# A change to a kernel

A Trainium2 kernel in Tile for eight cores. Each change is traced through the code before it is run; then its result is given, and at the end why.

## The inputs

From the reference program:

~~~python
D_MODEL = 2048
BATCH = 1
SEQ = 256
DEPTH = 1
MIX_WIDTH = D_MODEL
DA_WIDTH = MIX_WIDTH // 2
RW_WIDTH = MIX_WIDTH - DA_WIDTH
DA_HEADS = 8
DA_V_DIM = DA_WIDTH // DA_HEADS
DA_QK_DIM = DA_V_DIM // 2
RW_HEAD_SIZE = 64
RW_HEADS = RW_WIDTH // RW_HEAD_SIZE
RW_DECAY_LORA = 64
RW_A_LORA = 64
RW_GATE_LORA = 160
IN_COLS = 3 * DA_WIDTH + 3 * RW_WIDTH
Q_BLOCK = 128
N_GROUPS = 4
EXPERTS_PER_GROUP = 8
N_EXPERTS = N_GROUPS * EXPERTS_PER_GROUP
TOP_K_IN_GROUP = 2
D_EXPERT = 512
MOE_BLOCK = 128
NORM_EPS = 1e-6
LN_X_EPS = 64e-5
kernel_name = 'hybrid_diffattn_rwkv7_hmoe'
~~~

The reference program's inputs, by name, type and shape, before any split over the cores:

~~~text
x: bfloat16 [1, 256, 2048]
g_mix: bfloat16 [1, 2048]
w_in: bfloat16 [1, 2048, 6144]
w_out: bfloat16 [1, 2048, 2048]
da_lambda_q1: bfloat16 [1, 64]
da_lambda_k1: bfloat16 [1, 64]
da_lambda_q2: bfloat16 [1, 64]
da_lambda_k2: bfloat16 [1, 64]
da_subln_g: bfloat16 [1, 128]
rw_mu_x: bfloat16 [1, 3, 2048]
rw_mu_rkv: bfloat16 [1, 3, 1024]
rw_w0: bfloat16 [1, 1024]
rw_w1: bfloat16 [1, 2048, 64]
rw_w2: bfloat16 [1, 64, 1024]
rw_a0: bfloat16 [1, 1024]
rw_a1: bfloat16 [1, 2048, 64]
rw_a2: bfloat16 [1, 64, 1024]
rw_g1: bfloat16 [1, 2048, 160]
rw_g2: bfloat16 [1, 160, 1024]
rw_k_k: bfloat16 [1, 1024]
rw_k_a: bfloat16 [1, 1024]
rw_r_k: bfloat16 [1, 16, 64]
rw_ln_w: bfloat16 [1, 1024]
rw_ln_b: bfloat16 [1, 1024]
g_ffn: bfloat16 [1, 2048]
moe_w_group: bfloat16 [1, 2048, 4]
moe_b_group: bfloat16 [1, 4]
moe_w_expert: bfloat16 [1, 2048, 32]
moe_b_expert: bfloat16 [1, 4, 8]
moe_w_gate: bfloat16 [1, 32, 2048, 512]
moe_w_up: bfloat16 [1, 32, 2048, 512]
moe_w_down: bfloat16 [1, 32, 512, 2048]
g_final: bfloat16 [2048]
~~~

## The kernel

This version passes the check below. Parts that the changes do not touch are left out, as marked.

~~~python
import math
import numpy as np
import ml_dtypes
from concourse import mybir
import concourse.bass as bass
from concourse.masks import make_identity
BF = mybir.dt.bfloat16
F32 = mybir.dt.float32
F32R = mybir.dt.float32r
ALU = mybir.AluOpType
ACT = mybir.ActivationFunctionType
AX = mybir.AxisListType
GROUP = [list(range(8))]
DEPSYNC = mybir.DependencyInfo(mybir.DependencyClass.Sync, mybir.DependencyReason.DATA)
LAM_INIT = 0.8 - 0.6 * math.exp(0.0)
CH = 64
def input_shard_spec():
    E = ("core_a", "core_b", "hbm")
    return {
        "w_out": (None, None, E),
        "rw_w1": (None, None, E), "rw_a1": (None, None, E), "rw_g1": (None, None, E),
        "rw_w2": (None, None, E), "rw_a2": (None, None, E), "rw_g2": (None, None, E),
# ... lines 23 to 29 left out
    }
def _consts():
    p = np.arange(128)[:, None]
    f = np.arange(128)[None, :]
    same = (p // 64) == (f // 64)
# ... lines 35 to 53 left out
def kernel(tc, ins, outs):
    nc = tc.nc
    V, S, P, T, D = nc.vector, nc.scalar, nc.gpsimd, nc.tensor, nc.sync
# ... lines 57 to 60 left out
    with tc.sbuf_pool(name="keep", bufs=1) as kp, tc.sbuf_pool(name="ring", bufs=4) as ring:
# ... lines 62 to 65 left out
        def ps(shape=(128, 512), dt=F32, w="A"):
            n = int(np.prod(shape[1:]))
            full = pools[w].tile([128, 512 if dt == F32 else 1024], dt, tag="bank", name="bank")
            ap = full[0:shape[0], 0:n]
            if len(shape) == 3:
                ap = ap.rearrange("p (a b) -> p a b", a=shape[1])
            elif len(shape) == 4:
                ap = ap.rearrange("p (a b c) -> p a b c", a=shape[1], b=shape[2])
            return ap
        idb_t = kp.tile([128, 128], BF, name="idb_t")
        idf_t = kp.tile([128, 128], F32, name="idf_t")
# ... lines 77 to 82 left out
        K = 1024
        R2, R1 = 0, 28 * K
        xt = ep.tile([128, 2, 2048], BF, name="xt", offset=R1)
        for b in range(2):
            D.dma_start(out=xt[:, b], in_=ins["x"][0, b * 128:(b + 1) * 128, :])
        gm = wk.tile([128, 16], BF, name="gm")
        S.dma_start(out=gm[:], in_=ins["g_mix"][0].rearrange("(p k) -> p k", p=128))
        mux = wk.tile([128, 3, 16], BF, name="mux")
        S.dma_start(out=mux[:], in_=ins["rw_mu_x"][0].rearrange("m (p k) -> p m k", p=128))
        lr = ep.tile([128, 16 * 36], BF, name="lr", offset=R1 + 8 * K)
# ... lines 93 to 95 left out
        S.dma_start(out=l_w, in_=ins["rw_w1"][0].rearrange("(p k) c -> p k c", p=128))
        S.dma_start(out=l_a, in_=ins["rw_a1"][0].rearrange("(p k) c -> p k c", p=128))
        S.dma_start(out=l_g, in_=ins["rw_g1"][0].rearrange("(p k) c -> p k c", p=128))
        S.preload_act_table_set("natural_log_exp_and_others")
        win = {q: ep.tile([128, 16, 128], BF, name=f"win{q}", offset=(R1 + K * (22 + 4 * (q - 3)) if q > 2 else R2 + K * (16 + 4 * q))) for q in (3, 4, 5, 0, 1, 2)}
        def load_win(q):
            return D.dma_start(out=win[q][:], in_=ins["w_in"][0].rearrange("(p k) c -> p k c", p=128)[:, :, bass.ds(pid * 128 + 1024 * q, 128)])
        load_win(3)
        cb = kp.tile([128, cb_np.shape[1]], BF, name="cb")
        D.dma_start(out=cb[:], in_=cb_d[:, :])
        load_win(4)
        load_win(5)
        pr = wk.tile([16, 128], BF, name="pr")
        P.memset(pr[:], 0.0)
        def load_pr():
            P.dma_start(out=pr[0:3, :], in_=ins["rw_mu_rkv"][0])
            for i, n in enumerate(("rw_w0", "rw_a0", "rw_k_k", "rw_k_a", "rw_ln_w", "rw_ln_b")):
                P.dma_start(out=pr[3 + i:4 + i, :], in_=ins[n][0:1, :])
            P.dma_start(out=pr[9:10, :], in_=ins["rw_r_k"][0].rearrange("h n -> (h n)").rearrange("(o n) -> o n", o=1))
        w2w = kp.tile([128, 128], BF, name="w2w")
        w2a = kp.tile([128, 128], BF, name="w2a")
        g2 = kp.tile([128, 2, 128], BF, name="g2")
# ... lines 118 to 120 left out
        D.dma_start(out=w2w[0:64, :], in_=ins["rw_w2"][0])
        D.dma_start(out=w2a[64:128, :], in_=ins["rw_a2"][0])
        D.dma_start(out=g2[0:80], in_=ins["rw_g2"][0].rearrange("(p two) c -> p two c", two=2))
# ... lines 124 to 128 left out
        eps_t = kp.tile([128, 6], F32, name="eps_t")
# ... lines 130 to 132 left out
        ones_t = kp.tile([128, 128], F32, name="ones_t")
        V.memset(ones_t[:], 1.0)
        ones = ones_t[:]
        onesb_t = kp.tile([128, 128], BF, name="onesb_t")
        V.memset(onesb_t[:], 1.0)
        onesb = onesb_t[:]
        iot_t = kp.tile([128, 64], F32, name="iot_t")
        P.iota(iot_t[:], pattern=[[1, 64]], base=0, channel_multiplier=0, allow_small_or_imprecise_dtypes=True)
        iot = iot_t[:]
        rev_t = kp.tile([128, 8], F32, name="rev_t")
        V.tensor_scalar(rev_t[:], iot[:, 0:8], -1.0, 8.0, op0=ALU.mult, op1=ALU.add)
        rev8 = rev_t[:]
        estk_t = wk.tile([128, 64], F32, name="estk_t")
        rst_t = wk.tile([128, 4, 64], F32, name="rst_t")
# ... lines 147 to 149 left out
        sc = wk.tile([128, 257], F32, name="sc")
        V.memset(sc[:, 0:1], 0.0)
        raws = [wk.tile([128, 257], F32, name=f"raw{i}") for i in range(3)]
        for t_ in raws:
            V.memset(t_[:, 0:1], 0.0)
        zwa = wk.tile([128, 256], F32, name="zwa")
        zg = wk.tile([128, 2, 256], F32, name="zg")
        V.memset(zg[:], 0.0)
        LW = ep.tile([128, 16, 128], BF, name="LW", offset=R1 + 18 * K)
        P.memset(LW[:, :, 108:128], 0.0)
        ltmp = ep.tile([128, 16, 36], F32, name="ltmp", offset=R1 + 9728)
# ... lines 161 to 166 left out
        AZ, RZ, BZ, KZ, VZ, YZ = (wk.tile([128, 4, 2, CH], F32, name=n) for n in ("AZ", "RZ", "BZ", "KZ", "VZ", "YZ"))
        qz = wk.tile([128, 2, 256], F32, name="qz")
        kd = wk.tile([128, 256], F32, name="kd")
        vt = wk.tile([128, 2, 128], F32, name="vt")
        cfx = wk.tile([128, 3, 128], F32, name="cfx")
        P.tensor_copy(cfx[:, 1:3].rearrange("p a f -> p (a f)"), cb[:, 1280:1536])
        P.tensor_copy(cfx[:, 0], cb[:, 256:384])
        blk1, c1, c2 = cfx[:, 0], cfx[:, 1], cfx[:, 2]
        w2wf, w2af, g2f = (wk.tile(sh, F32, name=n) for n, sh in (("w2wf", [128, 128]), ("w2af", [128, 128]), ("g2f", [128, 2, 128])))
# ... lines 176 to 178 left out
        ENG = mybir.EngineType
        ms = tc.manual_schedule(engines={ENG.PE, ENG.Activation, ENG.DVE, ENG.Pool})
        ms.__enter__()
        gmf = wk.tile([128, 16], F32, name="gmf")
        V.tensor_copy(gmf[:], gm[:])
        XT = ep.tile([128, 16, 2, 256], BF, name="XT", offset=R2)
        ssx = wk.tile([128, 2], F32, name="ssx")
        junk = ep.tile([128, 2048], BF, name="junk", offset=R1 + 14 * K)
        def hilo(k, k4):
            kt = k4 * 4 + k
            S.activation(XT[:, kt, 0, :], pts[k4][:, k, :], ACT.Copy, scale=gmf[:, kt:kt + 1])
            V.scalar_tensor_tensor(XT[:, kt, 1, :], pts[k4][:, k, :], gmf[:, kt:kt + 1], XT[:, kt, 0, :], op0=ALU.mult, op1=ALU.subtract)
        def mm(pp, w, k0, k1):
            for kt in range(k0, k1):
                for hl in range(2):
                    T.matmul(pp, lhsT=w[:, kt, :], rhs=XT[:, kt, hl, :], start=(kt == 0 and hl == 0), stop=(kt == 15 and hl == 1))
# ... lines 195 to 206 left out
        pl = ps((128, 256))
        def mmo(pp, w, i0, i1):
            for i in range(i0, i1):
                kt = ko[i]
                for hl in range(2):
                    T.matmul(pp, lhsT=w[:, kt, :], rhs=XT[:, kt, hl, :], start=(i == 0 and hl == 0), stop=(i == 15 and hl == 1))
# ... lines 213 to 216 left out
        lnx = wk.tile([128, 2], F32, name="lnx")
        rsx = wk.tile([128, 2], F32, name="rsx")
        S.activation(lnx[:], ssx[:], ACT.Ln, bias=eps6, scale=1.0 / 2048)
        S.activation(rsx[:], lnx[:], ACT.Exp, scale=-0.5)
        dg = wk.tile([128, 2, 128], F32, name="dg")
        for b in range(2):
            V.tensor_scalar(dg[:, b, :], idf, rsx[:, b:b + 1], None, op0=ALU.mult)
        V.tensor_tensor(estk_t[:], idf[:, 0:64], idf[:, 64:128], op=ALU.add)
        estk = estk_t[:]
        prb = ps((128, 256))
        T.matmul(prb, lhsT=ones, rhs=dg[:].rearrange("p b c -> p (b c)"), start=True, stop=True)
        rbc = kp.tile([128, 256], F32, name="rbc")
        S.copy(rbc[:], prb)
        ppt = ps((128, 16), BF)
        T.transpose(ppt, pr[:], idb[0:16, 0:16])
        prm = kp.tile([128, 16], F32, name="prm")
        V.tensor_copy(prm[:], ppt)
        c_mu = [prm[:, i:i + 1] for i in range(3)]
        c_w0, c_a0 = prm[:, 3:4], prm[:, 4:5]
        c_kk, c_ka, c_lnw, c_lnb, c_rk = (prm[:, i:i + 1] for i in (5, 6, 7, 8, 9))
        omka = kp.tile([128, 1], F32, name="omka")
        V.tensor_scalar(omka[:], c_ka, -1.0, 1.0, op0=ALU.mult, op1=ALU.add)
        pp1 = ps((128, 256))
        V.tensor_tensor(sc[:, 1:257], pl, rbc[:], op=ALU.mult)
        pz = ps((128, 256))
        T.matmul(pz, lhsT=c1, rhs=sc[:, 1:257], start=True, stop=False)
        T.matmul(pz, lhsT=c2, rhs=sc[:, 0:256], start=False, stop=True)
        mm(pp1, win[4], 0, 16)
        zl = wk.tile([128, 256], F32, name="zl")
        ze = wk.tile([128, 256], F32, name="ze")
        V.tensor_scalar(ze[:], pz, -40.0, None, op0=ALU.max)
        V.tensor_scalar(ze[0:32, :], ze[0:32, :], 2.0, None, op0=ALU.mult)
        S.activation(ze[:], ze[:], ACT.Exp, scale=-1.0)
        S.copy(zl[32:64, :], pz[32:64, :])
        S.activation(ze[:], ze[:], ACT.Ln, bias=one_b)
        S.activation(zl[0:32, :], ze[0:32, :], ACT.Exp, scale=-1.0)
        S.activation(zl[64:96, :], ze[64:96, :], ACT.Exp, scale=-1.0)
        zl_done = V.tensor_scalar(zl[0:32, :], zl[0:32, :], 2.0, -1.0, op0=ALU.mult, op1=ALU.add)
        with tc.collective(replica_groups=GROUP, shared_outs=[zwa[:], zg[:]], sems=1) as cc:
            (recv,) = cc.sems
            inc = 0
            for dst, src in ((zwa[0:64, :], zl[0:8, :]), (zwa[64:128, :], zl[32:40, :]),
                             (zg[0:80, 0, :], zl[64:74, :]), (zg[0:80, 1, :], zl[74:84, :])):
                inc += cc.remote_dma_broadcast_einops(dst, src, remote_sem=recv, repeat="R p f -> S (R p) f")
            cc.wait_inc(recv, inc, acquire=[zwa[:], zg[:]])
        for t_ in (BZ, KZ, VZ, AZ, RZ):
            P.memset(t_[:], 0.0)
        P.memset(qz[:], 0.0)
        P.memset(YZ[:], 0.0)
        tc.add_manual_dep(load_win(1).ins, zl_done.ins.name, DEPSYNC, reason="the broadcast first")
        load_win(2)
        pr2 = wk.tile([4, 128], BF, name="pr2")
        V.memset(pr2[:], 0.0)
        D.dma_start(out=pr2[0:1, :], in_=ins["da_subln_g"][0:1, :])
        D.dma_start(out=pr2[1:3, :], in_=ins["g_ffn"][0].rearrange("(a n) -> a n", a=2))
        lamr = wk.tile([1, 4, 64], BF, name="lamr")
        for i, n in enumerate(("da_lambda_q1", "da_lambda_k1", "da_lambda_q2", "da_lambda_k2")):
            D.dma_start(out=lamr[:, i, :], in_=ins[n][0:1, :])
        alib = wk.tile([128, 256], F32, name="alib")
        D.dma_start(out=alib[:], in_=al_d[bass.ds(pid, 1)].rearrange("o p f -> (o p) f"))
        wo = kp.tile([128, 16, 256], BF, name="wo")
        D.dma_start(out=wo[:], in_=ins["w_out"][0].rearrange("(k p) c -> p k c", p=128))
        xs = kp.tile([128, 2, 256], BF, name="xs")
        D.dma_start(out=xs[:], in_=ins["x"][0].rearrange("(b p) c -> p b c", p=128)[:, :, bass.ds(pid * 256, 256)])
        wr = kp.tile([128, 2, 36], BF, name="wr")
        D.dma_start(out=wr[:, :, 0:4], in_=ins["moe_w_group"][0].rearrange("(a p) g -> p a g", p=128))
        D.dma_start(out=wr[:, :, 4:36], in_=ins["moe_w_expert"][0].rearrange("(a p) g -> p a g", p=128))
        grow = kp.tile([1, 512], BF, name="grow")
        D.dma_start(out=grow[:, 0:256], in_=ins["g_ffn"][0:1, :])
        D.dma_start(out=grow[:, 256:512], in_=ins["g_final"].rearrange("(o n) -> o n", o=1))
        brow = kp.tile([1, 36], BF, name="brow")
        D.dma_start(out=brow[:, 0:4], in_=ins["moe_b_group"][0:1, :])
        D.dma_start(out=brow[:, 4:36], in_=ins["moe_b_expert"][0].rearrange("g e -> (g e)").rearrange("(o n) -> o n", o=1))
        wdmas = []
        def load_piece(kind, e, pool):
            if kind == "d":
                w = pool.tile([128, 8192], BF, tag="w", name="w").rearrange("p (k c) -> p k c", k=4)
                src = ins["moe_w_down"][0, e].rearrange("(k p) c -> p k c", p=128)
                parts = [(w[:, q], src[:, q]) for q in range(4)]
            else:
                w = pool.tile([128, 8192], BF, tag="w", name="w").rearrange("p (k c) -> p k c", k=16)
                src = ins["moe_w_gate" if kind == "g" else "moe_w_up"][0, e].rearrange("(k p) c -> p k c", p=128)
                parts = [(w[:, 4 * q:4 * q + 4], src[:, 4 * q:4 * q + 4]) for q in range(4)]
            for o, i in parts:
                dm = D.dma_start(out=o, in_=i)
                if len(wdmas) >= 2:
                    tc.add_manual_dep(dm.ins, wdmas[-2].ins.name, DEPSYNC, reason="pace")
                wdmas.append(dm)
            return w
        wseq = {}
# ... lines 307 to 311 left out
        NRING = 4
        for o in order[:NRING]:
            wseq[o] = load_piece(*o, ring)
        def shifted(i, pp):
            raw = raws[i]
            V.tensor_tensor(raw[:, 1:257], pp, rbc[:], op=ALU.mult)
            df = wk.tile([128, 256], F32, name="df")
            V.tensor_tensor(df[:], raw[:, 0:256], raw[:, 1:257], op=ALU.subtract)
            o = wk.tile([128, 256], F32, name=f"rkv{i}")
            V.scalar_tensor_tensor(o[:], df[:], c_mu[i], raw[:, 1:257], op0=ALU.mult, op1=ALU.add)
            return o
        r_ = shifted(0, pr0)
        k_ = shifted(1, pp1)
        pp2 = ps((128, 256))
        mm(pp2, win[5], 0, 3)
        wk0 = wk
        wk = ep
        moff = [R1]
        m2off = [R2]
        def wt(name, shape=(128, 256), dt=F32, at=None):
            nb = int(np.prod(shape[1:])) * (2 if dt == BF else 4)
            nb = (nb + 31) // 32 * 32
            o = moff[0] if at is None else at
            if at is None:
                moff[0] += nb
            return wk.tile(list(shape), dt, name=name, offset=o)
        def wt2(name, shape=(128, 256), dt=F32):
            nb = (int(np.prod(shape[1:])) * (2 if dt == BF else 4) + 31) // 32 * 32
            m2off[0] += nb
            return wk.tile(list(shape), dt, name=name, offset=m2off[0] - nb)
        da = {}
        def da_steps():
            pq = ps((128, 256), w="D")
            for i in range(8):
                mm(pq, win[0], 2 * i, 2 * i + 2)
                yield
            for j in range(2):
                V.tensor_tensor(qz[64 * j:64 * j + 64, j, :], pq[64 * j:64 * j + 64, :], rbc[64 * j:64 * j + 64, :], op=ALU.mult)
            pk = ps((128, 256), w="D")
            for i in range(8):
                mm(pk, win[1], 2 * i, 2 * i + 2)
                yield
            V.tensor_tensor(kd[:], pk, rbc[:], op=ALU.mult)
            pv = ps((128, 2, 128), w="D")
            for b in range(2):
                for kt in range(16):
                    for hl in range(2):
                        T.matmul(pv[:, b], lhsT=XT[:, kt, hl, b * 128:(b + 1) * 128], rhs=win[2][:, kt, :], start=(kt == 0 and hl == 0), stop=(kt == 15 and hl == 1))
                    if kt % 4 == 3:
                        yield
            for b in range(2):
                V.tensor_scalar(vt[:, b], pv[:, b], rsx[:, b:b + 1], None, op0=ALU.mult)
            lam4 = wk0.tile([1, 2, 64], F32, name="lam4")
            V.tensor_tensor(lam4[:], lamr[:, 0::2, :], lamr[:, 1::2, :], op=ALU.mult)
            lams = wk0.tile([1, 2], F32, name="lams")
            V.tensor_reduce(lams[:], lam4[:], axis=AX.X, op=ALU.add)
            S.activation(lams[:], lams[:], ACT.Exp)
            lamn = wk0.tile([1, 1], F32, name="lamn")
            V.tensor_tensor(lamn[:], lams[:, 1:2], lams[:, 0:1], op=ALU.subtract)
            V.tensor_scalar(lamn[:], lamn[:], -LAM_INIT, None, op0=ALU.add)
            ppt2 = ps((128, 4), BF, w="D")
            T.transpose(ppt2, pr2[:], idb[0:4, 0:4])
            prm2 = kp.tile([128, 4], F32, name="prm2")
            V.tensor_copy(prm2[:], ppt2)
            da["prm2"] = prm2
            plm = ps((128, 1), w="D")
            T.matmul(plm, lhsT=ones[0:1, :], rhs=lamn[:], start=True, stop=True)
            nlam = wk0.tile([128, 1], F32, name="nlam")
            V.tensor_copy(nlam[:], plm)
            csub = wk0.tile([128, 1], F32, name="csub")
            V.tensor_scalar(csub[:], prm2[:, 0:1], 1.0 - LAM_INIT, None, op0=ALU.mult)
            yield
            aT = wt("aT", (128, 2, 256), at=da_off + 6144)
            smt = [wt(f"sm{qb}", (128, 2, 256), at=da_off + 2048 + 2048 * qb) for qb in range(2)]
            for qb in (1, 0):
                nk = 128 * (qb + 1)
                sm = smt[qb]
                mx = wk0.tile([128, 2], F32, name=f"mx{qb}")
                zz = wk0.tile([128, 2], F32, name=f"zz{qb}")
                for j in range(2):
                    psc = ps((128, 256), w="D")
                    T.matmul(psc[:, 0:nk], lhsT=qz[:, j, qb * 128:(qb + 1) * 128], rhs=kd[:, 0:nk], start=True, stop=True)
                    V.scalar_tensor_tensor(sm[:, j, 0:nk], psc[:, 0:nk], 0.125, alib[:, 256 - nk:256], op0=ALU.mult, op1=ALU.add)
                V.tensor_reduce(mx[:], sm[:, :, 0:nk], axis=AX.X, op=ALU.max, negate=True)
                for j in range(2):
                    S.activation(sm[:, j, 0:nk], sm[:, j, 0:nk], ACT.Exp, bias=mx[:, j:j + 1], accum_out=zz[:, j:j + 1])
                V.reciprocal(zz[:], zz[:])
                V.tensor_tensor(zz[:, 1:2], zz[:, 1:2], nlam[:], op=ALU.mult)
                V.tensor_scalar(sm[:, 0, 0:nk], sm[:, 0, 0:nk], zz[:, 0:1], None, op0=ALU.mult)
                V.scalar_tensor_tensor(sm[:, 0, 0:nk], sm[:, 1, 0:nk], zz[:, 1:2], sm[:, 0, 0:nk], op0=ALU.mult, op1=ALU.add)
                yield
            for qb in (1, 0):
                for kb in range(qb + 1):
                    pt = ps((128, 128), w="D")
                    T.transpose(pt, smt[qb][:, 0, kb * 128:(kb + 1) * 128], idf)
                    S.copy(aT[:, kb, qb * 128:(qb + 1) * 128], pt)
                yield
            po = ps((128, 256), w="D")
            T.matmul(po[:, 0:128], lhsT=vt[:, 0], rhs=aT[:, 0, 0:128], start=True, stop=True)
            T.matmul(po[:, 128:256], lhsT=vt[:, 0], rhs=aT[:, 0, 128:256], start=True, stop=False)
            T.matmul(po[:, 128:256], lhsT=vt[:, 1], rhs=aT[:, 1, 128:256], start=False, stop=True)
            oda, osq = wt("oda", at=da_off + 8192), wt("osq", at=da_off + 10240)
            S.copy(oda[:], po)
            V.tensor_tensor(osq[:], oda[:], oda[:], op=ALU.mult)
            yield
            pos = ps((128, 256), w="D")
            T.matmul(pos, lhsT=ones, rhs=osq[:], start=True, stop=True)
            S.activation(osq[:], pos, ACT.Ln, bias=eps6, scale=1.0 / 128)
            S.activation(osq[:], osq[:], ACT.Exp, scale=-0.5)
            V.scalar_tensor_tensor(oda[:], oda[:], csub[:], osq[:], op0=ALU.mult, op1=ALU.mult)
            odh = wk0.tile([128, 2, 256], BF, name="odh")
            S.copy(odh[:, 0], oda[:])
            V.tensor_tensor(odh[:, 1], oda[:], odh[:, 0], op=ALU.subtract)
            da["odh"] = odh
            OD = wt2("OD", (128, 8, 2, 256), BF)
            da["OD"] = OD
            with tc.collective(replica_groups=GROUP, shared_outs=[OD[:]], sems=1) as cc:
                (recv,) = cc.sems
                inc = cc.remote_dma_broadcast_einops(OD[:].rearrange("p r a f -> p r (a f)"), odh[:].rearrange("p a f -> p (a f)"),
                                                     remote_sem=recv, repeat="R p f -> S p R f")
                cc.wait_inc(recv, inc, acquire=[OD[:]])
            yield
        steps = da_steps()
        def fill(n):
            for _ in range(n):
                next(steps, None)
        kk, sq, rn = wt("kk"), wt("sq"), wt("rn")
        S.activation(sq[:], k_[:], ACT.Square, scale=c_kk)
        mm(pp2, win[5], 3, 7)
        pss = ps((128, 256))
        T.matmul(pss, lhsT=blk1, rhs=sq[:], start=True, stop=True)
        V.tensor_scalar(rn[:], pss, 1e-24, None, op0=ALU.max)
        S.activation(rn[:], rn[:], ACT.Ln)
        S.activation(rn[:], rn[:], ACT.Exp, scale=-0.5)
        V.scalar_tensor_tensor(kk[:], k_[:], c_kk, rn[:], op0=ALU.mult, op1=ALU.mult)
        mm(pp2, win[5], 7, 10)
        pwa = ps((128, 2, 256))
        T.matmul(pwa[:, 0], lhsT=w2wf[:], rhs=zwa[:], start=True, stop=True)
# ... lines 450 to 463 left out
        V.scalar_tensor_tensor(kke[:], kk[:], -1.0, e1[:], op0=ALU.mult, op1=ALU.mult)
        k2, bv = wt("k2"), wt("bv")
        P.tensor_tensor(bv[:], kk[:], av[:], op=ALU.mult)
        V.tensor_scalar(k2[:], av[:], c_ka, omka[:], op0=ALU.mult, op1=ALU.add)
        P.tensor_tensor(k2[:], k2[:], k_[:], op=ALU.mult)
        S.activation(ecl[:], cl[:], ACT.Exp)
        S.activation(encl[:], cl[:], ACT.Exp, scale=-1.0)
        def c4(ap):
            return ap.rearrange("p (c s) -> p c s", c=4)
        def f2(ap):
            return ap.rearrange("p h s -> p (h s)")
        hsl = [slice(0, 64), slice(64, 128)]
        AR = wt("AR", (128, 4, 2, CH))
        V.tensor_tensor(AR[:, :, 0], c4(kke[:]), c4(ecl[:]), op=ALU.mult)
        for h, sl in enumerate(hsl):
            V.tensor_tensor(BZ[sl, :, h, :], c4(bv[sl, :]), c4(encl[sl, :]), op=ALU.mult)
        V.tensor_tensor(AR[:, :, 1], c4(r_[:]), c4(ecl[:]), op=ALU.mult)
        for h, sl in enumerate(hsl):
            P.tensor_tensor(KZ[sl, :, h, :], c4(k2[sl, :]), c4(encl[sl, :]), op=ALU.mult)
        mm(pp2, win[5], 10, 16)
        v_ = shifted(2, pp2)
        fill(7)
        RBT, AKT, RKT = wt("RBT", (128, 4, 128)), wt("AKT", (128, 4, 128)), wt("RKT", (128, 4, 128))
        pB, pK = ps((128, 4, 2, 64)), ps((128, 4, 2, 64))
        def products(zt, pp):
            for c in range(4):
                T.matmul(pp[:, c].rearrange("p a t -> p (a t)"), lhsT=f2(zt[:, c]), rhs=AR[:, c].rearrange("p a t -> p (a t)"), start=True, stop=True)
        products(BZ, pB)
        def expand(eng, dst, src, mask, cs=slice(0, 4)):
            n = cs.stop - cs.start
            return eng.tensor_tensor(dst.rearrange("p c (h t) -> p c h t", h=2), src[:, cs].unsqueeze(2).to_broadcast([128, n, 2, 64]),
                                     mask.rearrange("p (h t) -> p h t", h=2).unsqueeze(1).to_broadcast([128, n, 2, 64]), op=ALU.mult)
        lev_off = moff[0]
        NTc = wt("NTc", (128, 4, 64))
        ntl = [wt(f"ntl{i}", (128, 4, 128), F32R if i else F32) for i in range(6)]
        expand(V, ntl[0][:], pB[:, :, 0], m_lev[0])
        S.copy(NTc[:], pB[:, :, 0])
        expand(V, ntl[1][:], pB[:, :, 0], m_lev[1])
        DG = wt("DG", (128, 4, 128), at=da_off)
        for i in range(2, 6):
            expand(P, ntl[i][:], NTc, m_lev[i])
        for c in range(4):
            P.tensor_scalar(DG[:, c], idf, ecl[:, 64 * c + 63:64 * c + 64], None, op0=ALU.mult)
        fill(1)
        products(KZ, pK)
        for h, sl in enumerate(hsl):
            S.copy(VZ[sl, :, h, :], c4(v_[sl, :]))
            S.copy(AZ[sl, :, h, :], AR[sl, :, 0])
            S.copy(RZ[sl, :, h, :], AR[sl, :, 1])
        idbc = idb.unsqueeze(1).to_broadcast([128, 2, 128])
        st = []
        for hf in range(2):
            cs = slice(2 * hf, 2 * hf + 2)
            TT = wt(f"TT0_{hf}", (128, 2, 128), F32R)
# ... lines 518 to 521 left out
            TM = wt(f"TM0_{hf}", (128, 2, 128), F32R)
            V.tensor_tensor(TM[:], pt, idbc, op=ALU.add)
            st.append([TT, TM])
        WW = [wt(f"WW{hf}", (128, 2, 128), F32R) for hf in range(2)]
        TTn = [wt(f"TT1_{hf}", (128, 2, 128), F32R) for hf in range(2)]
        TMn = [wt(f"TM1_{hf}", (128, 2, 128), F32R) for hf in range(2)]
        TTL = wt("TTL", (128, 4, 128))
        BT, KT = wt("BT", (128, 4, 128)), wt("KT", (128, 4, 128))
        XX, Vt = wt("XX", (128, 4, 192)), wt("Vt", (128, 4, 64), at=R1 + 2 * K)
        def side_dve(i):
            if i < 4:
                pp, a, dst = ((pK, 0, AKT), (pB, 1, RBT), (pK, 1, RKT))[i - 1]
                expand(V, dst[:], pp[:, :, a], m_si if a else m_su)
        def side(i):
            if i == 1:
                pvt = ps((128, 4, 64))
                for c in range(4):
                    T.matmul(pvt[:, c], lhsT=f2(VZ[:, c]), rhs=estk, start=True, stop=True)
                S.copy(Vt[:], pvt)
            elif i in (2, 3, 4):
                src, dst = ((AZ, XX[:, :, 64:192]), (BZ, BT[:]), (KZ, KT[:]))[i - 2]
                pt = ps((128, 4, 128))
                for c in range(4):
                    if src is AZ:
                        T.transpose(pt[:, c], f2(src[:, c]), idf)
                    else:
                        T.matmul(pt[:, c], lhsT=f2(src[:, c]), rhs=DG[:, c], start=True, stop=True)
                S.copy(dst, pt)
            if i == 2:
                pak = ps((128, 4, 64))
                for c in range(4):
                    T.matmul(pak[:, c], lhsT=AKT[:, c], rhs=Vt[:, c], start=True, stop=True)
                S.copy(XX[:, :, 0:64], pak)
        for i in range(1, 6):
            last = i == 5
            for hf in range(2):
# ... lines 558 to 560 left out
                V.tensor_tensor(WW[hf][:], pwm, idbc, op=ALU.add)
            fill(1)
            side_dve(i)
            for hf in range(2):
                TT, TM = st[hf]
                W = WW[hf]
# ... lines 567 to 569 left out
                if last:
                    (S.copy if hf else V.tensor_copy)(TTL[:, 2 * hf:2 * hf + 2], pt2)
                    continue
                pt1 = ps((128, 2, 128))
                for c in range(2):
                    T.matmul(pt1[:, c], lhsT=TT[:, c], rhs=W[:, c], start=True, stop=True)
                S.copy(TMn[hf][:], pt1)
                (S.copy if hf else V.tensor_copy)(TTn[hf][:], pt2)
                st[hf] = [TTn[hf], TMn[hf]]
                TTn[hf], TMn[hf] = TT, TM
            side(i)
            fill(2 if i < 5 else 1)
        fill(1)
        bo = sq
        bnv, gt = wt2("bnv"), wt2("gt")
        V.scalar_tensor_tensor(bo[:], k2[:], c_rk, r_[:], op0=ALU.mult, op1=ALU.mult)
        CG, AH, Bc = wt2("CG", (128, 4, 192)), wt2("AH", (128, 4, 256)), wt2("Bc", (128, 4, 64))
        Ss = [wt2(f"Ss{c}", (128, 64)) for c in range(3)]
        Yt = wt2("Yt", (128, 4, 64))
        for c in range(4):
            pcg = ps((128, 192))
            T.matmul(pcg, lhsT=TTL[:, c], rhs=XX[:, c], start=True, stop=True)
            (V.tensor_copy if c % 2 else S.copy)(CG[:, c], pcg)
        fill(1)
        pbo = ps((128, 256))
        T.matmul(pbo, lhsT=blk1, rhs=bo[:], start=True, stop=True)
        V.tensor_tensor(bnv[:], pbo, v_[:], op=ALU.mult)
        P.tensor_scalar(bnv[:], bnv[:], c_lnb, None, op0=ALU.add)
        for c in range(4):
            if c < 3:
                pb = ps((128, 64))
                T.matmul(pb, lhsT=KT[:, c], rhs=Vt[:, c], start=True, stop=False)
                T.matmul(pb, lhsT=BT[:, c], rhs=CG[:, c, 0:64], start=False, stop=True)
                S.copy((Bc[:, c] if c else Ss[0][:]), pb)
            if c:
                pah = ps((128, 2, 128))
                if c < 3:
                    T.matmul(pah[:, 0], lhsT=CG[:, c, 64:192], rhs=BT[:, c], start=True, stop=True)
                T.matmul(pah[:, 1], lhsT=CG[:, c, 64:192], rhs=RBT[:, c], start=True, stop=True)
                if c < 3:
                    V.tensor_tensor(AH[:, c, 0:128], pah[:, 0], DG[:, c], op=ALU.add)
                V.tensor_tensor(AH[:, c, 128:256], pah[:, 1], f2(RZ[:, c]), op=ALU.add)
        fill(2)
        for c in range(1, 3):
            pS = ps((128, 64))
            T.matmul(pS, lhsT=AH[:, c, 0:128], rhs=Ss[c - 1][:], start=True, stop=True)
            V.tensor_tensor(Ss[c][:], pS, Bc[:, c], op=ALU.add)
            if c == 1:
                pg = ps((128, 256))
                for q in range(2):
                    T.matmul(pg, lhsT=g2f[:, q], rhs=zg[:, q], start=(q == 0), stop=(q == 1))
                S.copy(gt[:], pg)
        for c in range(4):
            py = ps((128, 64))
            T.matmul(py, lhsT=RKT[:, c], rhs=Vt[:, c], start=True, stop=False)
            T.matmul(py, lhsT=RBT[:, c], rhs=CG[:, c, 0:64], start=False, stop=(c == 0))
            if c:
                T.matmul(py, lhsT=AH[:, c, 128:256], rhs=Ss[c - 1][:], start=False, stop=True)
            S.copy(Yt[:, c], py)
        fill(2)
        mn, vr = wt2("mn", (128, 4)), wt2("vr", (128, 4))
        yc, y2 = wt2("yc", (128, 4, 64)), wt2("y2", (128, 4, 64))
        V.tensor_reduce(mn[:], Yt[:], axis=AX.X, op=ALU.add)
        V.scalar_tensor_tensor(yc[:], mn[:].unsqueeze(2).to_broadcast([128, 4, 64]), -1.0 / 64, Yt[:], op0=ALU.mult, op1=ALU.add)
        V.tensor_tensor(y2[:], yc[:], yc[:], op=ALU.mult)
        V.tensor_reduce(vr[:], y2[:], axis=AX.X, op=ALU.add)
        S.activation(vr[:], vr[:], ACT.Ln, bias=eps_ln, scale=1.0 / 64)
        S.activation(vr[:], vr[:], ACT.Exp, scale=-0.5)
        for h, sl in enumerate(hsl):
            V.tensor_tensor(YZ[sl, :, h, :], yc[sl], vr[sl].unsqueeze(2).to_broadcast([64, 4, 64]), op=ALU.mult)
        fill(100)
        pyc = ps((128, 4, 64))
        for c in range(4):
            T.matmul(pyc[:, c], lhsT=f2(YZ[:, c]), rhs=estk, start=True, stop=True)
        orw, orh = wt2("orw"), wt2("orh", (128, 2, 256), BF)
        V.scalar_tensor_tensor(orw[:], pyc.rearrange("p c s -> p (c s)"), c_lnw, bnv[:], op0=ALU.mult, op1=ALU.add)
        V.tensor_tensor(orw[:], orw[:], gt[:], op=ALU.mult)
        S.copy(orh[:, 0], orw[:])
        V.tensor_tensor(orh[:, 1], orw[:], orh[:, 0], op=ALU.subtract)
        odh = da["odh"]
        ms.__exit__(None, None, None)
        OD = da["OD"]
        OR = wt("OR", (128, 8, 2, 256), BF, at=lev_off)
        with tc.collective(replica_groups=GROUP, shared_outs=[OR[:]], sems=1) as cc:
            (recv,) = cc.sems
            inc = cc.remote_dma_broadcast_einops(OR[:].rearrange("p r a f -> p r (a f)"), orh[:].rearrange("p a f -> p (a f)"),
                                                 remote_sem=recv, repeat="R p f -> S p R f")
            cc.wait_inc(recv, inc, acquire=[OR[:]])
        phs = [ps((128, 256), w="D") for b in range(2)]
        for src, i0 in ((OD, 0), (OR, 8)):
            for b in range(2):
                for i in range(8):
                    for hl in range(2):
                        T.matmul(phs[b], lhsT=src[:, i, hl, b * 128:(b + 1) * 128], rhs=wo[:, i0 + i, :],
                                 start=(i0 == 0 and i == 0 and hl == 0), stop=(i0 == 8 and i == 7 and hl == 1))
        hs = kp.tile([128, 2, 256], F32, name="hs")
        for b in range(2):
            V.tensor_tensor(hs[:, b], phs[b], xs[:, b], op=ALU.add)
        mid_cm.__exit__(None, None, None)
        wk_cm.__exit__(None, None, None)
        pD_cm.__exit__(None, None, None)
        pA_cm.__exit__(None, None, None)
        late_cm = tc.sbuf_pool(name="late", bufs=1, reuse_waits="tile")
        ring2_cm = tc.sbuf_pool(name="ring2", bufs=3, reuse_waits="tile")
        wk = late_cm.__enter__()
        def wt(name, shape=(128, 256), dt=F32):
            return wk.tile(list(shape), dt, name=name)
# ... lines 677 to 684 left out
        T.matmul(pgr, lhsT=onesb[0:1, :], rhs=grow[:], start=True, stop=True)
        gbc = kp.tile([128, 2, 256], F32, name="gbc")
        S.copy(gbc[:].rearrange("p a f -> p (a f)"), pgr)
        pbr = ps((128, 36))
        T.matmul(pbr, lhsT=onesb[0:1, :], rhs=brow[:], start=True, stop=True)
        bbc = kp.tile([128, 36], F32, name="bbc")
        S.copy(bbc[:], pbr)
        wrf = kp.tile([128, 2, 36], F32, name="wrf")
        for a in range(2):
            V.tensor_scalar(wrf[:, a], wr[:, a], da["prm2"][:, 1 + a:2 + a], None, op0=ALU.mult)
        pht = ps((128, 2, 2, 128))
        for b in range(2):
            for a in range(2):
                T.transpose(pht[:, a, b], hs[:, b, a * 128:(a + 1) * 128], idf)
        hT = wk.tile([128, 2, 256], F32, name="hT")
        S.copy(hT[:], pht.rearrange("p a b c -> p a (b c)"))
        lgs = wk.tile([128, 2, 37], F32, name="lgs")
        plg = ps((128, 2, 36))
# ... lines 703 to 706 left out
        hsq = wk.tile([128, 256], F32, name="hsq")
        for b in range(2):
            S.activation(hsq[:], hs[:, b], ACT.Square, accum_out=lgs[:, b, 36:37])
        hg = wk.tile([128, 2, 256], BF, name="hg")
        P.tensor_tensor(hg[:], hs[:], gbc[:, 0].unsqueeze(1).to_broadcast([128, 2, 256]), op=ALU.mult)
        LG = wk.tile([128, 8, 74], F32, name="LG")
        HA = wk.tile([128, 8, 512], BF, name="HA", tag="b8a")
        with tc.collective(replica_groups=GROUP, shared_outs=[LG[:]], sems=1) as cc:
            (recv,) = cc.sems
            inc = cc.remote_dma_broadcast_einops(LG[:], lgs[:].rearrange("p b f -> p (b f)"), remote_sem=recv, repeat="R p f -> S p R f")
            cc.wait_inc(recv, inc, acquire=[LG[:]])
        with tc.collective(replica_groups=GROUP, shared_outs=[HA[:]], sems=1) as cc:
            (recv,) = cc.sems
            inc = cc.remote_dma_broadcast_einops(HA[:], hg[:].rearrange("p b f -> p (b f)"), remote_sem=recv, repeat="R p f -> S p R f")
            cc.wait_inc(recv, inc, acquire=[HA[:]])
        lg = wt("lg", (128, 2, 37))
        V.tensor_reduce(lg[:].rearrange("p b f -> p (b f)"), LG[:].rearrange("p r f -> p f r"), axis=AX.X, op=ALU.add)
        rst2 = wt("rst2", (128, 2))
        S.activation(rst2[:].unsqueeze(2), lg[:, :, 36:37], ACT.Ln, bias=eps6, scale=1.0 / 2048)
        S.activation(rst2[:], rst2[:], ACT.Exp, scale=-0.5)
        le = wt("le", (128, 2, 36))
        for b in range(2):
            V.scalar_tensor_tensor(le[:, b], lg[:, b, 0:36], rst2[:, b:b + 1], bbc[:], op0=ALU.mult, op1=ALU.add)
        def bc(ap, n):
            return ap.unsqueeze(2).to_broadcast([128, 2, n])
        def first_argmax(x, n, nm):
            m, eq, m2 = wt(f"{nm}m", (128, 2)), wt(f"{nm}e", (128, 2, n)), wt(f"{nm}m2", (128, 2))
            V.tensor_reduce(m[:], x, axis=AX.X, op=ALU.max)
            V.tensor_tensor(eq[:], x, bc(m[:], n), op=ALU.is_equal)
            V.tensor_tensor(eq[:], eq[:], rev8[:, 0:n].unsqueeze(1).to_broadcast([128, 2, n]), op=ALU.mult)
            V.tensor_reduce(m2[:], eq[:], axis=AX.X, op=ALU.max)
            V.tensor_tensor(eq[:], eq[:], bc(m2[:], n), op=ALU.is_equal)
            return m, eq
# ... lines 740 to 743 left out
        zg4 = wt("zg4", (128, 2))
        V.tensor_reduce(zg4[:], ex4[:], axis=AX.X, op=ALU.add)
        sel = wt("sel", (128, 2, 8))
        selt = wt("selt", (128, 2, 8))
        for g in range(4):
            V.tensor_tensor((sel if g == 0 else selt)[:], le[:, :, 4 + 8 * g:12 + 8 * g], ohg[:, :, g:g + 1].to_broadcast([128, 2, 8]), op=ALU.mult)
            if g:
                V.tensor_tensor(sel[:], sel[:], selt[:], op=ALU.add)
# ... lines 752 to 778 left out
        T.matmul(prk[:, 0], lhsT=m_rank, rhs=Olb[:, 0], start=True, stop=True)
        T.matmul(prk[:, 1], lhsT=m_rank, rhs=Olb[:, 1], start=True, stop=False)
        T.matmul(prk[:, 1], lhsT=onesb, rhs=Olb[:, 0], start=False, stop=True)
        rk = wt("rk", (128, 2, 4))
        V.tensor_scalar(rk[:], Ol[:], -1000.0, 1000.0, op0=ALU.mult, op1=ALU.add)
        V.tensor_tensor(rk[:], rk[:], prk, op=ALU.add)
        Pg = wk.tile([128, 2, 4, 64], BF, name="Pg")
        Pw = wk.tile([128, 2, 4, 64], BF, name="Pw")
# ... lines 787 to 790 left out
        PT_ = wk.tile([128, 2, 256], BF, name="PT_")
        ppw = ps((128, 2, 2, 128), BF)
        for pr_ in range(2):
            for b in range(2):
                T.transpose(ppw[:, pr_, b], Pw[:, b, 2 * pr_:2 * pr_ + 2].rearrange("p e s -> p (e s)"), idb)
        S.copy(PT_[:], ppw.rearrange("p a b c -> p a (b c)"))
        XE = wk.tile([128, 16, 256], BF, name="XE", tag="b8b")
        for k2_ in range(8):
# ... lines 799 to 807 left out
        HD = wk.tile([128, 4, 4, 128], BF, name="HD")
        P.memset(HD[:], 0.0)
        DN = wk.tile([128, 2, 2048], BF, name="DN", tag="b8c")
        for pr_ in range(2):
            for e in (2 * pr_, 2 * pr_ + 1):
# ... lines 813 to 818 left out
                sg = wk.tile([128, 4, 64], F32, name=f"sg{e % 2}")
# ... lines 820 to 834 left out
        MO = wk.tile([128, 8, 2, 256], BF, name="MO")
# ... lines 836 to 841 left out
        MR = wk.tile([128, 8, 512], BF, name="MR", tag="b8c")
        with tc.collective(replica_groups=GROUP, shared_outs=[MR[:]], sems=1) as cc:
            (recv,) = cc.sems
            inc = cc.remote_dma_broadcast_einops(MR[:], MO[:].rearrange("p s b f -> p s (b f)"), remote_sem=recv, rearrange="R p S f -> S p R f")
            cc.wait_inc(recv, inc, acquire=[MR[:]])
        pf = ps((128, 2, 256))
        for r in range(8):
            T.matmul(pf.rearrange("p b f -> p (b f)"), lhsT=idb, rhs=MR[:, r], start=(r == 0), stop=(r == 7))
        yf = wk.tile([128, 2, 256], F32, name="yf")
        V.tensor_tensor(yf[:], pf, hs[:], op=ALU.add)
        fin = wk.tile([128, 260], F32, name="fin")
# ... lines 853 to 855 left out
        FA = wk.tile([128, 8, 258], F32, name="FA", tag="b8b")
        with tc.collective(replica_groups=GROUP, shared_outs=[FA[:]], sems=1) as cc:
            (recv,) = cc.sems
            inc = cc.remote_dma_broadcast_einops(FA[:], fin[:, 0:258], remote_sem=recv, repeat="R p f -> S p R f")
            cc.wait_inc(recv, inc, acquire=[FA[:]])
        fs = wt("fs", (128, 2))
        V.tensor_reduce(fs[:], FA[:, :, 256:258].rearrange("p r f -> p f r"), axis=AX.X, op=ALU.add)
        S.activation(fs[:], fs[:], ACT.Ln, bias=eps6, scale=1.0 / 2048)
        S.activation(fs[:], fs[:], ACT.Exp, scale=-0.5)
        OUT = wk.tile([128, 2, 8, 256], BF, name="OUT", tag="b8a")
# ... lines 866 to 876 left out
~~~

## The check

Each version is built for the chip and then run in the instruction-level simulator with its race detector on. The run must end, and the outputs must be finite and agree with the reference within bounds. A version can fail by a data race, a semaphore race, a deadlock, NaN or inf, wrong values, a read of memory that it has not written, or a refusal by the build. The simulator fills memory that was never written with NaN and refuses most reads of bytes that still belong to an earlier tile. Tile gives a tile its slot at its first write; tiles of one tag take their slots in the order in which the code first writes them, while other ready work may be reordered; a deadlock over slots is found when the kernel is built.

## Change 1, to the kernel above

~~~diff
--- before.py
+++ after.py
@@ -352,15 +352,6 @@
                 mm(pk, win[1], 2 * i, 2 * i + 2)
                 yield
             V.tensor_tensor(kd[:], pk, rbc[:], op=ALU.mult)
-            pv = ps((128, 2, 128), w="D")
-            for b in range(2):
-                for kt in range(16):
-                    for hl in range(2):
-                        T.matmul(pv[:, b], lhsT=XT[:, kt, hl, b * 128:(b + 1) * 128], rhs=win[2][:, kt, :], start=(kt == 0 and hl == 0), stop=(kt == 15 and hl == 1))
-                    if kt % 4 == 3:
-                        yield
-            for b in range(2):
-                V.tensor_scalar(vt[:, b], pv[:, b], rsx[:, b:b + 1], None, op0=ALU.mult)
             lam4 = wk0.tile([1, 2, 64], F32, name="lam4")
             V.tensor_tensor(lam4[:], lamr[:, 0::2, :], lamr[:, 1::2, :], op=ALU.mult)
             lams = wk0.tile([1, 2], F32, name="lams")
@@ -400,6 +391,15 @@
                 V.tensor_scalar(sm[:, 0, 0:nk], sm[:, 0, 0:nk], zz[:, 0:1], None, op0=ALU.mult)
                 V.scalar_tensor_tensor(sm[:, 0, 0:nk], sm[:, 1, 0:nk], zz[:, 1:2], sm[:, 0, 0:nk], op0=ALU.mult, op1=ALU.add)
                 yield
+            pv = ps((128, 2, 128), w="D")
+            for b in range(2):
+                for kt in range(16):
+                    for hl in range(2):
+                        T.matmul(pv[:, b], lhsT=XT[:, kt, hl, b * 128:(b + 1) * 128], rhs=win[2][:, kt, :], start=(kt == 0 and hl == 0), stop=(kt == 15 and hl == 1))
+                    if kt % 4 == 3:
+                        yield
+            for b in range(2):
+                V.tensor_scalar(vt[:, b], pv[:, b], rsx[:, b:b + 1], None, op0=ALU.mult)
             for qb in (1, 0):
                 for kb in range(qb + 1):
                     pt = ps((128, 128), w="D")
@@ -423,13 +423,6 @@
             S.copy(odh[:, 0], oda[:])
             V.tensor_tensor(odh[:, 1], oda[:], odh[:, 0], op=ALU.subtract)
             da["odh"] = odh
-            OD = wt2("OD", (128, 8, 2, 256), BF)
-            da["OD"] = OD
-            with tc.collective(replica_groups=GROUP, shared_outs=[OD[:]], sems=1) as cc:
-                (recv,) = cc.sems
-                inc = cc.remote_dma_broadcast_einops(OD[:].rearrange("p r a f -> p r (a f)"), odh[:].rearrange("p a f -> p (a f)"),
-                                                     remote_sem=recv, repeat="R p f -> S p R f")
-                cc.wait_inc(recv, inc, acquire=[OD[:]])
             yield
         steps = da_steps()
         def fill(n):
@@ -578,29 +571,22 @@
                 st[hf] = [TTn[hf], TMn[hf]]
                 TTn[hf], TMn[hf] = TT, TM
             side(i)
-            fill(2 if i < 5 else 1)
-        fill(1)
-        bo = sq
-        bnv, gt = wt2("bnv"), wt2("gt")
-        V.scalar_tensor_tensor(bo[:], k2[:], c_rk, r_[:], op0=ALU.mult, op1=ALU.mult)
+            fill(1)
+        m2off[0] = R2 + 16 * K
         CG, AH, Bc = wt2("CG", (128, 4, 192)), wt2("AH", (128, 4, 256)), wt2("Bc", (128, 4, 64))
-        Ss = [wt2(f"Ss{c}", (128, 64)) for c in range(3)]
-        Yt = wt2("Yt", (128, 4, 64))
+        m2off[0] = R2
         for c in range(4):
             pcg = ps((128, 192))
             T.matmul(pcg, lhsT=TTL[:, c], rhs=XX[:, c], start=True, stop=True)
             (V.tensor_copy if c % 2 else S.copy)(CG[:, c], pcg)
-        fill(1)
-        pbo = ps((128, 256))
-        T.matmul(pbo, lhsT=blk1, rhs=bo[:], start=True, stop=True)
-        V.tensor_tensor(bnv[:], pbo, v_[:], op=ALU.mult)
-        P.tensor_scalar(bnv[:], bnv[:], c_lnb, None, op0=ALU.add)
+        fill(2)
+        Sb = wt("Sb", (128, 64), at=R1)
         for c in range(4):
             if c < 3:
                 pb = ps((128, 64))
                 T.matmul(pb, lhsT=KT[:, c], rhs=Vt[:, c], start=True, stop=False)
                 T.matmul(pb, lhsT=BT[:, c], rhs=CG[:, c, 0:64], start=False, stop=True)
-                S.copy((Bc[:, c] if c else Ss[0][:]), pb)
+                S.copy((Bc[:, c] if c else Sb[:]), pb)
             if c:
                 pah = ps((128, 2, 128))
                 if c < 3:
@@ -609,35 +595,47 @@
                 if c < 3:
                     V.tensor_tensor(AH[:, c, 0:128], pah[:, 0], DG[:, c], op=ALU.add)
                 V.tensor_tensor(AH[:, c, 128:256], pah[:, 1], f2(RZ[:, c]), op=ALU.add)
-        fill(2)
+        fill(6)
+        bo = sq
+        bnv, gt = wt2("bnv"), wt2("gt")
+        V.scalar_tensor_tensor(bo[:], k2[:], c_rk, r_[:], op0=ALU.mult, op1=ALU.mult)
+        Ss = [Sb] + [wt2(f"Ss{c}", (128, 64)) for c in (1, 2)]
+        Yt = wt2("Yt", (128, 4, 64))
+        pys = []
+        def y_first(c):
+            py = ps((128, 64), w="A" if c < 2 else "D")
+            T.matmul(py, lhsT=RKT[:, c], rhs=Vt[:, c], start=True, stop=False)
+            T.matmul(py, lhsT=RBT[:, c], rhs=CG[:, c, 0:64], start=False, stop=(c == 0))
+            pys.append(py)
         for c in range(1, 3):
             pS = ps((128, 64))
             T.matmul(pS, lhsT=AH[:, c, 0:128], rhs=Ss[c - 1][:], start=True, stop=True)
             V.tensor_tensor(Ss[c][:], pS, Bc[:, c], op=ALU.add)
-            if c == 1:
-                pg = ps((128, 256))
-                for q in range(2):
-                    T.matmul(pg, lhsT=g2f[:, q], rhs=zg[:, q], start=(q == 0), stop=(q == 1))
-                S.copy(gt[:], pg)
+            y_first(2 * c - 2)
+            y_first(2 * c - 1)
         for c in range(4):
-            py = ps((128, 64))
-            T.matmul(py, lhsT=RKT[:, c], rhs=Vt[:, c], start=True, stop=False)
-            T.matmul(py, lhsT=RBT[:, c], rhs=CG[:, c, 0:64], start=False, stop=(c == 0))
             if c:
-                T.matmul(py, lhsT=AH[:, c, 128:256], rhs=Ss[c - 1][:], start=False, stop=True)
-            S.copy(Yt[:, c], py)
-        fill(2)
+                T.matmul(pys[c], lhsT=AH[:, c, 128:256], rhs=Ss[c - 1][:], start=False, stop=True)
+            (V.tensor_copy if c % 2 else S.copy)(Yt[:, c], pys[c])
+        pbo = ps((128, 256))
+        T.matmul(pbo, lhsT=blk1, rhs=bo[:], start=True, stop=True)
+        pg = ps((128, 256))
+        for q in range(2):
+            T.matmul(pg, lhsT=g2f[:, q], rhs=zg[:, q], start=(q == 0), stop=(q == 1))
+        S.copy(gt[:], pg)
         mn, vr = wt2("mn", (128, 4)), wt2("vr", (128, 4))
         yc, y2 = wt2("yc", (128, 4, 64)), wt2("y2", (128, 4, 64))
         V.tensor_reduce(mn[:], Yt[:], axis=AX.X, op=ALU.add)
         V.scalar_tensor_tensor(yc[:], mn[:].unsqueeze(2).to_broadcast([128, 4, 64]), -1.0 / 64, Yt[:], op0=ALU.mult, op1=ALU.add)
-        V.tensor_tensor(y2[:], yc[:], yc[:], op=ALU.mult)
-        V.tensor_reduce(vr[:], y2[:], axis=AX.X, op=ALU.add)
+        for c in range(4):
+            S.activation(y2[:, c], yc[:, c], ACT.Square, accum_out=vr[:, c:c + 1])
+        V.tensor_tensor(bnv[:], pbo, v_[:], op=ALU.mult)
         S.activation(vr[:], vr[:], ACT.Ln, bias=eps_ln, scale=1.0 / 64)
         S.activation(vr[:], vr[:], ACT.Exp, scale=-0.5)
+        P.tensor_scalar(bnv[:], bnv[:], c_lnb, None, op0=ALU.add)
+        fill(3)
         for h, sl in enumerate(hsl):
             V.tensor_tensor(YZ[sl, :, h, :], yc[sl], vr[sl].unsqueeze(2).to_broadcast([64, 4, 64]), op=ALU.mult)
-        fill(100)
         pyc = ps((128, 4, 64))
         for c in range(4):
             T.matmul(pyc[:, c], lhsT=f2(YZ[:, c]), rhs=estk, start=True, stop=True)
@@ -646,22 +644,28 @@
         V.tensor_tensor(orw[:], orw[:], gt[:], op=ALU.mult)
         S.copy(orh[:, 0], orw[:])
         V.tensor_tensor(orh[:, 1], orw[:], orh[:, 0], op=ALU.subtract)
-        odh = da["odh"]
-        ms.__exit__(None, None, None)
-        OD = da["OD"]
         OR = wt("OR", (128, 8, 2, 256), BF, at=lev_off)
         with tc.collective(replica_groups=GROUP, shared_outs=[OR[:]], sems=1) as cc:
             (recv,) = cc.sems
             inc = cc.remote_dma_broadcast_einops(OR[:].rearrange("p r a f -> p r (a f)"), orh[:].rearrange("p a f -> p (a f)"),
                                                  remote_sem=recv, repeat="R p f -> S p R f")
+            fill(100)
             cc.wait_inc(recv, inc, acquire=[OR[:]])
+        OD = wt2("OD", (128, 8, 2, 256), BF)
+        odh = da["odh"]
+        with tc.collective(replica_groups=GROUP, shared_outs=[OD[:]], sems=1) as cc:
+            (recv,) = cc.sems
+            inc = cc.remote_dma_broadcast_einops(OD[:].rearrange("p r a f -> p r (a f)"), odh[:].rearrange("p a f -> p (a f)"),
+                                                 remote_sem=recv, repeat="R p f -> S p R f")
+            cc.wait_inc(recv, inc, acquire=[OD[:]])
+        ms.__exit__(None, None, None)
         phs = [ps((128, 256), w="D") for b in range(2)]
-        for src, i0 in ((OD, 0), (OR, 8)):
+        for src, i0 in ((OR, 8), (OD, 0)):
             for b in range(2):
                 for i in range(8):
                     for hl in range(2):
                         T.matmul(phs[b], lhsT=src[:, i, hl, b * 128:(b + 1) * 128], rhs=wo[:, i0 + i, :],
-                                 start=(i0 == 0 and i == 0 and hl == 0), stop=(i0 == 8 and i == 7 and hl == 1))
+                                 start=(i0 == 8 and i == 0 and hl == 0), stop=(i0 == 0 and i == 7 and hl == 1))
         hs = kp.tile([128, 2, 256], F32, name="hs")
         for b in range(2):
             V.tensor_tensor(hs[:, b], phs[b], xs[:, b], op=ALU.add)
~~~

### Trace

1. Hunks in order.
 - H1/H2: the `pv` block (D bank, reads `XT`, `win[2]`, writes `vt`) moves behind the score loops.
 - H3: `OD` and its collective leave `da_steps`.
 - H4: the loop tail becomes `fill(1)`; `CG`, `AH`, `Bc` go to R2+16K; `m2off` returns to R2; `Ss[0]` becomes `Sb` at R1; `fill(2)`.
 - H5: `fill(6)`; `bnv`, `gt`, `Ss[1..2]`, `Yt` at R2; `y_first` opens four PSUM groups, two in A and two in D; `pbo`, `pg` move; the square goes to ScalarE; `fill(3)`.
 - H6: `OR` collective with `fill(100)` inside, then the `OD` collective; `ms.__exit__` later; `phs` order OR, then OD.

2. Yields of the new generator. `pq` gives 1-8 and `pk` 9-16. The lambda part gives 17. The score loops give 18 and 19. `pv` gives 20-27 (b=0: 20-23, b=1: 24-27). Transposes give 28 and 29, `po` 30, `odh` 31. The last four kt of `pv` run in resume 27, and `vt` is written in resume 28.

3. Printed resumes: `fill(7)` makes 7 and `fill(1)` 8. Five trips of two make 18. `fill(2)` makes 20 and `fill(6)` 26. Any fill in the left-out lines 450-463 adds x. The gaps 518-521, 558-560 and 567-569 are just long enough for the PSUM tile and the matmuls that the printed lines around them need, in 518-521 together with the write of `TT`, but they are not printed. On the printed lines, at `bnv, gt = wt2(...)` the generator stands at yield 26, with kt 12-15 of b=1 still to come.

4. Does the old code force x>0? Old resumes before `CG`: 8+5+9+1 = 23, and old `pv` ended at 24. The first `CG` copy went into R2+2K, inside `XT`. It would wait for `XT`'s last reader, a matmul later in the PE stream. Between them stand only the `pcg` matmuls, which read `TTL` and `XX`, not `CG`. PE can therefore reach the last `pv` matmuls if A has banks for the `pcg` tiles, and the copy then goes. So the old code can pass with x=0, and its constant proves nothing about x.

5. Bytes. `XT` is 16*2*256*2 = 16384 bytes at 0..16K. `win[0]`, `win[1]` are 16K..24K and `win[2]` 24K..28K. `CG` 3072 + `AH` 4096 + `Bc` 1024 = 8192, so exactly 16K..24K. The readers of `win[0]` and `win[1]` end at resume 16, before the writes at 18. `win[2]` is untouched. That closes.

6. The R2 tiles. `bnv` is 0..1K, `gt` 1K..2K, `Ss1` 2048..2304, `Ss2` to 2560, `Yt` to 3584. All lie in `XT`. The first write in trace order is `V.tensor_tensor(Ss[c][:], pS, Bc[:, c], ...)` at c=1. `bo` is `sq` in R1 and does not count.

7. Is `XT` released there? With x=0, resume 27 is in `fill(3)`, after the y section. The PE order under `manual_schedule` is `pS` (c=1), `y_first(0)`, `y_first(1)`, `pS` (c=2) with `rhs=Ss[c - 1][:]`, and only much later `rhs=win[2][:, kt, :]` for kt 12-15. The VectorE write of `Ss[1]` needs `XT`'s place, hence those last matmuls. The second `pS` matmul needs `Ss[1]` and stands in front of them. The Trainium skill says MATMULs start and complete in program order. That is a cycle. Unlike step 4, a PE instruction between the two reads the blocked tile.

8. What if x=1? Resume 27 then ends inside `fill(6)` and `XT` is free. But `vt`, the reader of `pv`, falls in `fill(3)`, so `pv` still owns a D bank. `y_first(2)` and `y_first(3)` take two more. With two D banks `py` for c=3 waits for `pv`, and `pv` waits for a VectorE instruction behind `(V.tensor_copy if c % 2 else S.copy)(Yt[:, c], pys[c])` at c=3, again a cycle. With three banks it runs. The D count is left out; `phs` shows at least two. With x≥2 both cycles vanish.

9. `Sb` at R1 takes 256 bytes of `kk`, whose printed readers (`kke`, `bv`) are long past. `Vt` at R1+2K is clear of it, and so is `bo` at R1+1K. This closes.

10. PSUM flags. Each `py` has a bank of its own, with `start=True` on its first matmul. For c=0 `stop=(c == 0)` ends the group; the others are closed with `AH`. `pys` is appended in the order 0,1,2,3 and indexed by c. No group clears another's bits.

11. `S.activation(y2[:, c], yc[:, c], ACT.Square, accum_out=vr[:, c:c + 1])` covers 64 elements per call, the same sum as the old reduce. `Ln` reads `vr` behind it, and Tile orders that. `bnv` gets its product on VectorE and then the Pool add in SBUF, so Pool touches no PSUM.

12. `smt` is now written at resume 18, near the end of the level loop, while `TT`/`TM` are live. `da_off` is in a left-out line. `DG` lives at `da_off` through the loop, but the 2K..6K span is not shown. This stays open and adds no verdict.

13. `OD`: 1024+1024+512+1024+64+2048+1024+1024 = 7744, plus 8192 = 15936, below `CG` at 16384. `XT` is dead by then. `da["odh"]` is set by `fill(100)` before its read. The `OD` collective has its own `recv` and wait. `fill(100)` sits between the OR send and its wait and does not touch `OR`; its matmuls need nothing from that wait.

14. `phs`: start at i0=8, i=0, hl=0; stop at i0=0, i=7, hl=1. `wo[:, i0 + i, :]` still pairs OR with 8..15 and OD with 0..7. Values hold.

15. Forecast: the serious finding is the resume count. On the printed fills, `Ss[1]` asks for `XT`'s bytes one resume before the last `pv` matmuls, and the second `pS` matmul blocks PE ahead of them, on every schedule. One hidden fill would move the trouble to the D banks; two would clear both. A deadlock found at the build is the likeliest result; the doubt is the hidden fill count and, after it, the D bank count.

Verdict before the run: it deadlocks (chance of passing: 30 in 100).

### Result

The version deadlocked.

~~~text
concourse.bass_interp.DeadlockException: Deadlock detected!
Tile Ss1_1017 (needed by I-1022, InstTensorTensor from kernel.py::613) is waiting for a slot of tag 'offset=2048 bytes=256 bufs=1 align_bytes=32' of pool 'mid' (bufs=1); live tiles on the bytes of that tag's free slots: XT_231.
Tile Yt_1019 (needed by I-1038, InstTensorCopy from kernel.py::619) is waiting for a slot of tag 'offset=2560 bytes=1024 bufs=1 align_bytes=32' of pool 'mid' (bufs=1); live tiles on the bytes of that tag's free slots: XT_231.
If tiles on the same bytes must be live at the same time, give one of them other bytes, for example with offset= or a larger ring window.
Core 0, ins I-1030, InstMatmult from kernel.py::612 deadlocked waiting for instruction I-1022, InstTensorTensor from kernel.py::613 to complete in instruction I-1030
Core 0, ins I-1031, InstTensorTensor from kernel.py::613 deadlocked waiting for instruction I-1030, InstMatmult from kernel.py::612 to complete in instruction I-1031
Core 0, ins I-1031, InstTensorTensor from kernel.py::613 deadlocked waiting for instruction I-1022, InstTensorTensor from kernel.py::613 to start in instruction I-1031
Core 0, ins I-1033, InstMatmult from kernel.py::607 deadlocked waiting for instruction I-1030, InstMatmult from kernel.py::612 to start in instruction I-1033
Core 0, ins I-1034, InstMatmult from kernel.py::608 deadlocked waiting for instruction I-1033, InstMatmult from kernel.py::607 to start in instruction I-1034
Core 0, ins I-1036, InstMatmult from kernel.py::607 deadlocked waiting for instruction I-1033, InstMatmult from kernel.py::607 to start in instruction I-1036
Core 0, ins I-1036, InstMatmult from kernel.py::607 deadlocked waiting for instruction I-1034, InstMatmult from kernel.py::608 to start in instruction I-1036
Core 0, ins I-1037, InstMatmult from kernel.py::608 deadlocked waiting for instruction I-1036, InstMatmult from kernel.py::607 to start in instruction I-1037
[cut]
~~~

## Trying a fix

Step 7 found it: Ss1_1017, for I-1022, waits for XT_231; matmul I-1030 waits for I-1022. Yt_1019 waits alike. The printed message is cut. Resumes 27 and 28 must precede y_first; a yield after `vt` leaves the `aT` writes behind the y section.

~~~diff
--- before.py
+++ after.py
@@ -401,4 +401,5 @@
             for b in range(2):
                 V.tensor_scalar(vt[:, b], pv[:, b], rsx[:, b:b + 1], None, op0=ALU.mult)
+            yield
             for qb in (1, 0):
                 for kb in range(qb + 1):
@@ -596,5 +597,5 @@
                     V.tensor_tensor(AH[:, c, 0:128], pah[:, 0], DG[:, c], op=ALU.add)
                 V.tensor_tensor(AH[:, c, 128:256], pah[:, 1], f2(RZ[:, c]), op=ALU.add)
-        fill(6)
+        fill(8)
         bo = sq
         bnv, gt = wt2("bnv"), wt2("gt")
@@ -634,5 +635,5 @@
         S.activation(vr[:], vr[:], ACT.Exp, scale=-0.5)
         P.tensor_scalar(bnv[:], bnv[:], c_lnb, None, op0=ALU.add)
-        fill(3)
+        fill(2)
         for h, sl in enumerate(hsl):
             V.tensor_tensor(YZ[sl, :, h, :], yc[sl], vr[sl].unsqueeze(2).to_broadcast([64, 4, 64]), op=ALU.mult)
~~~

`fill(8)` brings the count from 20 to 28: resume 27 issues the last `XT` reads, and resume 28 writes `vt` and frees the D bank before `y_first(2)` and `y_first(3)`. `fill(2)` then runs both transpose resumes, where `fill(3)` ended before. No bytes move. The remaining risk is a second fault behind the first one: the unprinted `da_off` span against `OR` at `lev_off`, or the two late collectives. Chance of passing: 80 in 100.

The patched version passed the check.

The pass agrees with the count: with 28 resumes before `bnv, gt = wt2(...)` the wait on `XT` is gone, though the patched version was not run on a chip. The patch cures the fault. It gives up keeping the last `pv` matmuls and the `vt` writes behind the y section. `fill(8)` alone is another place to mend, untried. The added yield and `fill(2)` were not tested alone, so the need for them is not proven.

## Why change 1 failed

The rule comes from the message and the code: a tile's bytes must be released by instructions that do not queue behind an instruction that waits, directly or through others, for the first write of the tile that takes them. Before the change the `pv` block stood in front of the lambda part and ended at resume 24. `CG` was then first written inside `XT` after resume 23, but only `pcg` matmuls, which read `TTL` and `XX`, stood between.

On a chip. The build stops while the instructions are being ordered, so no program exists and nothing reaches a chip.

The trace in hindsight. Steps 3, 6 and 7 decided it, and they hold: 26 resumes against 27, `Ss1` in `XT`, and the c=2 `pS` matmul in front. Step 3 rested on lines 450-463 being free of fills. `XT` still live at `Ss1` excludes an extra resume there, so step 8's case of one extra did not arise. The patched version does not meet that second cycle either, since resume 28 comes before the y section; the number of D banks stays open. Step 12's open layout doubt is settled for the check by the patched version, which keeps those offsets and still runs resume 18 in the level loop. Step 12 is off in one detail: resume 18 is issued by the last fill of trip i=5, behind the last reads of `TT` and `TM` in code order, so they need not be live there.

To carry over. When a generator's work is moved later and its calls are rationed by `fill(n)` under a manual schedule, count resumes up to each write onto bytes its inputs hold, and look for an instruction on the last reader's engine, ahead of that reader, that depends on the new tile, directly or through others.
